# A change to a kernel

A Trainium2 kernel in Tile. Each change is traced through the code before it is run; then its result is given, and at the end why.

## The inputs

From the reference program:

~~~python
D_MODEL = 1024
BATCH = 1
SEQ = 256
DEPTH = 1
N_MIXERS = 2
MLSTM_HEADS = 4
MLSTM_DK = 128
MLSTM_DV = D_MODEL // MLSTM_HEADS
MLSTM_CHUNK = 128
QK_WIDTH = MLSTM_HEADS * MLSTM_DK
V_WIDTH = MLSTM_HEADS * MLSTM_DV
N_GATE_COLS = 4 * MLSTM_HEADS
MLSTM_IN_WIDTH = 2 * QK_WIDTH + 2 * V_WIDTH + N_GATE_COLS
FORGET_BIAS = 3.0
POOL_WINDOWS = (2, 4, 8, 16)
POOL_GROUPS = len(POOL_WINDOWS)
POOL_GROUP_WIDTH = D_MODEL // POOL_GROUPS
D_FF = 4 * D_MODEL
PLE_DIM = 256
N_MLSTM_LAYERS = (DEPTH + N_MIXERS - 1) // N_MIXERS
N_POOL_LAYERS = DEPTH // N_MIXERS
EPS = 1e-6
CHUNK = 64
Q_BLOCK = 128
FOX_HEADS = 8
FOX_HEAD_DIM = 64
FOX_WIDTH = FOX_HEADS * FOX_HEAD_DIM
RWKV_HEADS = 8
RWKV_HEAD_DIM = 64
RWKV_WIDTH = RWKV_HEADS * RWKV_HEAD_DIM
W_LORA = 64
A_LORA = 64
G_LORA = 128
GN_EPS = 64e-5
PEER_HEADS = 8
PEER_N_KEYS = 128
PEER_N_EXPERTS = PEER_N_KEYS * PEER_N_KEYS
PEER_HALF = 128
PEER_TOPK = 16
PEER_TOKEN_BLOCK = 128
DN_ALPHA = (2 * DEPTH) ** 0.25
LN_EPS = 1e-5
def setup_inputs(seed=0):
    out = dict(first_inputs(seed))
    for name, value in second_inputs(seed + 1).items():
        if name != "x":
            out[name + "_2"] = value
    return out
def setup_inputs(seed=0):
    import zlib
    import numpy as np
    out = dict(_drawn_inputs(seed))
    spreads = {}
    factors = {'norm_ple': 5.877,
     'ple_gate_b': 26.945,
     'fox_f_bias_2': 38.144,
     'rwkv_w2_2': 8.0,
     'rwkv_k_k_2': 37.732,
     'rwkv_k_a_2': 3.901,
     'rwkv_ln_g_2': 4.872,
     'rwkv_ln_b_2': 33.527,
     'ln1_b_2': 3.963,
     'ln2_b_2': 5.682}
    for name, (base, spread) in spreads.items():
        noise = np.random.default_rng([zlib.crc32(name.encode()), seed]).standard_normal(out[name].shape)
        drawn = base * np.exp(spread * noise) if base else spread * noise
        out[name] = __import__('jax').numpy.asarray(drawn.astype(out[name].dtype))
    for name, factor in factors.items():
        out[name] = (out[name] * factor).astype(out[name].dtype)
    return out
~~~

## The kernel

This version passes the check below. Parts that the changes do not touch are left out, as marked.

~~~python
import math
from contextlib import ExitStack
from itertools import chain
import concourse.bass as bass
import concourse.tile as tile
from concourse import mybir
from concourse._compat import with_exitstack
F = mybir.dt.float32
R = mybir.dt.float32r
BF = mybir.dt.bfloat16
I32 = mybir.dt.int32
U32 = mybir.dt.uint32
AF = mybir.ActivationFunctionType
OP = mybir.AluOpType
PSUM = bass.MemoryType.PSUM
S, D = 256, 1024
BIG = 1e30
MAN = {mybir.EngineType.DVE}
@with_exitstack
def block_kernel(ctx: ExitStack, tc: tile.TileContext, I, out):
    nc = tc.nc
    V, A, T, G = nc.vector, nc.scalar, nc.tensor, nc.gpsimd
# ... lines 23 to 31 stand in the diff
    xtp = xts.enter_context(tc.tile_pool(name="xtp", bufs=1, side="right"))
    psA = ctx.enter_context(tc.tile_pool(name="psA", bufs=4, space=PSUM))
    psB = ctx.enter_context(tc.tile_pool(name="psB", bufs=4, space=PSUM))
    rcx = ExitStack()
    rc = rcx.enter_context(tc.tile_pool(name="rwkv_c", bufs=1))
    b1 = ExitStack()
    res = b1.enter_context(tc.tile_pool(name="res", bufs=2))
    jkp = b1.enter_context(tc.tile_pool(name="jkp", bufs=1))
    def pa():
        return psA.tile([128, 512], F, tag="a", name="pa")
    def pb():
# ... lines 43 to 49 stand in the diff
        nc.sync.dma_start(out=x0[:, :, c * 512:(c + 1) * 512], in_=row_major(I["x"][0][:, c * 512:(c + 1) * 512]))
    x_load(0)
    jp = const.tile([128, 128], I32, name="jp")
    G.iota(jp, pattern=[[1, 128]], base=0, channel_multiplier=-1)
    def cmp_const(nm, src, val, op, pool=const):
        t = pool.tile([128, 128], F, name=nm)
        V.tensor_scalar(t, src, float(val), None, op0=op)
        return t
# ... lines 58 to 64 stand in the diff
                  ("mlstm_head_norm", 8), ("rwkv_mu_2", 14), ("rwkv_a0_2", 4),
                  ("rwkv_k_k_2", 4), ("rwkv_k_a_2", 4), ("rwkv_r_k_2", 4)):
        src = I[nm]
        if len(src.shape) == 2:
            src = src[0]
        G.dma_start(out=vecs_raw[r:r + n, :], in_=src.rearrange("(k p) -> k p", p=128))
        vec_rows[nm] = r
# ... lines 72 to 74 left out
    def row_const(nm, src1d, n, pool=const, **kw):
        t = pool.tile([128, n], F, name=nm, **kw)
        G.dma_start(out=t, in_=bcast(src1d, n))
        return t
    man0 = ExitStack()
    man0.enter_context(tc.manual_schedule(engines=MAN | {mybir.EngineType.Activation}))
    mix_ps = pb()
    T.matmul(mix_ps[:, :8], lhsT=mix_row, rhs=ident[:8, :8], start=True, stop=True)
    def warm(n):
        ps = pb()
        for _ in range(n):
            T.matmul(ps[:, :128], lhsT=ident, rhs=ident, start=True, stop=True)
    warm(4)
    mix_col = const.tile([128, 8], F, name="mix_col")
    V.tensor_copy(mix_col, mix_ps[:, :8])
    vecs = const.tile([128, 128], F, name="vecs")
    def vec(nm, k):
        if nm == "norm_mix":
            return mix_col[:, k:k + 1]
        c = vec_rows[nm] + k
        return vecs[:, c:c + 1]
    bg_bc = row_const("bg_bc", I["mlstm_b_gates"][0].rearrange("a b -> (a b)"), 16)
    pgb_bc = row_const("pgb_bc", I["ple_gate_b"][0], D, res, tag="row")
# ... lines 98 to 101 left out
    def rsqrt_steps(v, n):
        t = sm.tile([128, n], I32, tag=f"rq0_{n}", name="rq0")
        V.tensor_scalar(t, v.bitcast(I32), 1, None, op0=OP.logical_shift_right)
        yi = sm.tile([128, n], I32, tag=f"rq1_{n}", name="rq1")
        V.tensor_scalar(yi, t, -1.0, float(0x5F3759DF), op0=OP.mult, op1=OP.add)
        y = yi.bitcast(F)
        hv = sm.tile([128, n], F, tag=f"rq2_{n}", name="rq2")
        V.tensor_scalar(hv, v, -0.5, None, op0=OP.mult)
        for it in range(3):
            a = sm.tile([128, n], F, tag=f"rq3_{n}", name="rq3")
# ... lines 112 to 117 left out
            y2 = sm.tile([128, n], F, tag=f"rq4_{n}", name="rq4")
# ... lines 119 to 121 left out
    def rms_stats(h, eps=1e-6, n=D):
        ss = sm.tile([128, 2], F, tag="ss", name="ss")
        for t in range(2):
            junk = jkp.tile([128, D], BF, tag="junk", name="junk")
# ... lines 126 to 129 left out
    def to_T(h, tbs, gain, tag="xt", nk=8, pool=xtp, cs=None, lazy=False, bank=pb):
        x1 = pool.tile([128, nk, S], R, tag=tag + "1", name=tag + "1")
        x2 = pool.tile([128, nk, S], R, tag=tag + "2", name=tag + "2")
        def pair(k0, tbs=tbs):
# ... lines 134 to 140 left out
            if cs is not None:
                A.activation(out=x1[:, k0:k0 + 2, sl], in_=p3[:, :, sl], func=AF.Copy, scale=cs)
                V.scalar_tensor_tensor(x2[:, k0:k0 + 2, sl], p3[:, :, sl], cs,
                                       x1[:, k0:k0 + 2, sl].bitcast(F), op0=OP.mult, op1=OP.subtract)
            elif gain is None:
                A.activation(out=x1[:, k0:k0 + 2, sl], in_=p3[:, :, sl], func=AF.Copy)
                V.tensor_tensor(x2[:, k0:k0 + 2, sl], p3[:, :, sl],
                                x1[:, k0:k0 + 2, sl].bitcast(F), op=OP.subtract)
            else:
# ... lines 150 to 152 left out
                for k in range(2):
                    g = vec(gain, k0 + k)
                    V.scalar_tensor_tensor(x2[:, k0 + k, sl], p3[:, k, sl], g,
                                           x1[:, k0 + k, sl].bitcast(F), op0=OP.mult,
                                           op1=OP.subtract)
        if lazy:
            return x1, x2, pair
        for k0 in range(0, nk, 2):
            pair(k0)
        return x1, x2
    def wload(W, k0, kn, pieces, eng=None, tags=("w1", "w2")):
        cn = sum(n for _, n in pieces)
        raw = wraw.tile([128, WF], F, tag="raw", name="raw")
        ring, width = rings[turn[0] % len(rings)]
        turn[0] += 1
        w1, w2 = (ring.tile([128, width], R, tag=w, name="w") for w in tags)
        v = lambda a: a[:, :kn * cn].rearrange("p (k c) -> p k c", c=cn)
        o = 0
        for c0, n in pieces:
            nc.sync.dma_start(out=v(raw)[:, :, o:o + n],
                              in_=W[k0 * 128:(k0 + kn) * 128, c0:c0 + n].rearrange("(k p) c -> p k c", p=128))
            o += n
        A.activation(out=w1[:, :kn * cn], in_=raw[:, :kn * cn], func=AF.Copy)
        (eng or V).tensor_tensor(w2[:, :kn * cn], raw[:, :kn * cn], w1[:, :kn * cn].bitcast(F), op=OP.subtract)
        return v(w1), v(w2)
# ... lines 178 to 182 left out
    def gemm(W, pieces, xt, jobs, nk=8, pair=None, order=None):
        x1, x2 = xt
        cn = sum(n for _, n in pieces)
        kc = min(nk, WF // cn)
        first = {j[1]: n for n, j in reversed(list(enumerate(jobs)))}
        last = {j[1]: n for n, j in enumerate(jobs)}
        order = order or range(0, nk, kc)
        if pair is not None:
            pair(order[0])
        for n, k0 in enumerate(order):
            kn = min(kc, nk - k0)
            w1, w2 = wload(W, k0, kn, pieces)
            if pair is not None and n + 1 < len(order):
                pair(order[n + 1])
            for kk in range(kn):
                k = k0 + kk
                for n, (o, bank, t, a, b) in enumerate(jobs):
                    st = k == order[0] and first[bank] == n
                    en = k == order[-1] + kn - 1 and last[bank] == n
                    if t is None:
                        a, e = a if isinstance(a, tuple) else (a, min(a + 128, cn))
                        mm3(o, (w1[:, kk, a:e], w2[:, kk, a:e]), (x1[:, k, :b], x2[:, k, :b]), st, en)
                    else:
                        ts = slice(t * 128, (t + 1) * 128)
                        mm3(o, (x1[:, k, ts], x2[:, k, ts]), (w1[:, kk, a:b], w2[:, kk, a:b]), st, en)
# ... lines 208 to 211 left out
    def split_gemm(xt, load, between):
        ps, ws = [pa(), pa()], []
        for t in range(2):
            for m in range(4):
                if t == 0:
                    ws.append(load(m))
# ... lines 218 to 222 left out
    def feat_gemm(W, pieces, xt, bank=None):
        nb = sum(n for _, n in pieces) // 128
        ps = [(bank or pa)() for _ in range((nb + 1) // 2)]
# ... lines 226 to 228 left out
    def row_bc(col2, nm):
# ... lines 230 to 233 left out
        o = jkp.tile([128, S], F, tag="rowbc", name=nm, bufs=2)
        V.tensor_copy(o, ps[:, :S])
        return o
    def logsig(src, n, m):
        ab = sm.tile([128, n, m], F, tag="ls0", name="ls0", bufs=1)
        V.scalar_tensor_tensor(ab, src, -1.0, src, op0=OP.mult, op1=OP.max)
        e = sm.tile([128, n, m], F, tag="ls1", name="ls1", bufs=1)
        A.activation(out=e, in_=ab, func=AF.Exp, scale=-1.0)
        l = sm.tile([128, n, m], F, tag="ls2", name="ls2", bufs=1)
        A.activation(out=l, in_=e, func=AF.Ln, bias=1.0)
        o = sm.tile([128, n, m], F, tag="ls3", name="ls3", bufs=1)
        V.scalar_tensor_tensor(o, src, 0.0, l, op0=OP.min, op1=OP.subtract)
        return o
    w_in = I["mlstm_w_in"][0]
    H = 4
    mx = ExitStack()
    mp = mx.enter_context(tc.tile_pool(name="mlstm", bufs=1))
    mw = mx.enter_context(tc.tile_pool(name="mlstm_w", bufs=2))
    gTp = pb()
    ops = [pa(), pa()]
    x1, x2, pair = to_T(x0, (0, 1), "norm_mix", lazy=True)
    xt = x1, x2
    def first_pair(k0):
        if k0 == 2:
            x_load(1)
        pair(k0)
    gemm(w_in, ((2560, 528),), xt,
         [(ops[t], t, t, 0, 512) for t in range(2)] + [(gTp[:16, :S], 2, None, 512, S)], pair=first_pair)
    rstd = rms_stats(x0)
    man0.close()
    rbc = row_bc(rstd, "rbc")
    vec_ps = pb()
    T.transpose(vec_ps[:, :128], vecs_raw, ident)
    V.tensor_copy(vecs, vec_ps[:, :128])
    gT = mp.tile([16, S], F, name="gT")
    A.activation(out=gT, in_=gTp[:16, :S], func=AF.Copy)
# ... lines 270 to 280 stand in the diff
    for t in range(2):
        V.scalar_tensor_tensor(gt[:, t], gps[:, t * 16:(t + 1) * 16], rstd[:, t:t + 1], bg_bc,
                               op0=OP.mult, op1=OP.add)
    so = mp.tile([128, 2, D], F, name="so")
# ... lines 285 to 296 left out
    for t in range(2):
        for d in range(2):
# ... lines 299 to 303 left out
            T.matmul(o, lhsT=tri if d == 0 else low, rhs=lo[:, t], start=not full, stop=True)
# ... lines 305 to 312 left out
    for t in range(2):
        o = grp[:8, t * 128:(t + 1) * 128]
        T.matmul(o, lhsT=gp[:, t, 0], rhs=ident, start=True, stop=False)
        T.matmul(o, lhsT=gp[:, 1 - t, 1], rhs=anti, start=False, stop=True)
# ... lines 317 to 333 left out
    for t in range(2):
        T.matmul(mbp[:, t * 4:(t + 1) * 4], lhsT=anti, rhs=mt[:, 1 - t, 4:8], start=True, stop=True)
# ... lines 336 to 433 left out
    x1, x2, pair = to_T(h1, (0, 1), "norm_mlp", lazy=True, bank=pa)
    xt = x1, x2
    for c in range(2):
        ps = tok_gemm(I["mlstm_w_out"][0], c * 512, ht, order=(4, 6, 0, 2),
                      pair=lambda k0: hpair(k0) if c == 0 and k0 < 4 else None)
# ... lines 439 to 446 left out
    with tc.tile_pool(name="mlp", bufs=2) as lp:
# ... lines 448 to 472 left out
        for b in range(7):
            xi = lp.tile([128, 128], I32, name="xi", bufs=1)
            xj = lp.tile([128, 128], I32, name="xj", bufs=1)
# ... lines 476 to 481 left out
            V.tensor_scalar(xg, xj, 0.0, None, op0=OP.is_equal)
            if b == 0:
                l0 = lp.tile([128, 128], F, name="l0", bufs=1)
                V.scalar_tensor_tensor(l0, xf, 1.0, xg, op0=OP.is_equal, op1=OP.mult)
            else:
                V.scalar_tensor_tensor(lvl[:, b], xf, 1.0, xg, op0=OP.is_equal, op1=OP.mult)
# ... lines 488 to 495 left out
        di = lp.tile([128, 129], I32, name="di", bufs=1)
# ... lines 497 to 502 left out
        for n0 in range(0, 32, 4):
# ... lines 504 to 506 left out
            for k in range(4):
                w1, w2 = wload(I["mlp_w2"][0], n0 + k, 1, ((0, D),))
                for t in range(2):
                    ts = slice(t * 128, (t + 1) * 128)
                    for c in range(2):
                        cs = slice(c * 512, (c + 1) * 512)
                        mm3(acc[t][c], (s1[:, k, ts], s2[:, k, ts]), (w1[:, 0, cs], w2[:, 0, cs]),
                            n0 + k == 0, n0 + k == 31)
        h2 = res.tile([128, 2, D], F, tag="h", name="h2")
# ... lines 516 to 519 left out
    ALPHA = 2.0 ** 0.25
    nf_bc = row_const("nf_bc", I["norm_final"], D, res, tag="row")
    xa = xap.tile([128, 2, D], F, name="xa")
    plx = ExitStack()
    lp = plx.enter_context(tc.tile_pool(name="ple", bufs=1))
    pr = lp.tile([128, 2, 256], F, name="pr")
    nc.sync.dma_start(out=pr, in_=row_major(I["p"][0, 0]))
    p1, p2 = to_T(pr, (0, 1), None, tag="pt", nk=2, pool=lp)
    pw = lp.tile([128, 2, D], F, name="pw")
    for c in range(2):
        ps = tok_gemm(I["ple_w"][0], c * 512, (p1, p2), nk=2, bank=pb)
        for t in range(2):
            A.activation(out=pw[:, t, c * 512:(c + 1) * 512], in_=ps[t], func=AF.Copy)
    xt = to_T(h2, (0, 1), "norm_ple", bank=pa)
    rstd = rms_stats(h2)
    fvx, wszx = ExitStack(), ExitStack()
    fv = fvx.enter_context(tc.tile_pool(name="fox_v", bufs=1, side="right"))
    vF = fv.tile([128, 2, 512], F, name="vF")
    rings[:] = rings * 3 + [(wszx.enter_context(tc.tile_pool(name="wsz", bufs=2, side="right")), D)] * 2
    turn[0] = 0
    h3 = res.tile([128, 2, D], F, tag="h", name="h3")
    Wg = I["ple_gate_w"][0]
    nfs = lp.tile([128, D], F, name="nfs")
    A.activation(out=nfs, in_=nf_bc, func=AF.Copy, scale=ALPHA * math.sqrt(D))
    ss = sm.tile([128, 2, 2], F, tag="ss4", name="ss4")
    def gated(t, c, ps):
# ... lines 546 to 553 left out
        junk = jkp.tile([128, D], BF, tag="junk", name="junk")
        A.activation(out=junk[:, :512], in_=h3[:, t, cs], func=AF.Square, accum_out=ss[:, t, c:c + 1])
        yield
    def normed(t, ps):
        yield from gated(t, 1, ps)
        v = sm.tile([128, 1], F, tag="lnv", name="lnv")
        V.scalar_tensor_tensor(v, ss[:, t, 0:1], D * 1e-6, ss[:, t, 1:2], op0=OP.add, op1=OP.add)
# ... lines 561 to 566 left out
    for t, ps in enumerate(tok_gemm(Wg, 0, xt)):
        for _ in gated(t, 0, ps):
            pass
    man0 = ExitStack()
    man0.enter_context(tc.manual_schedule(engines=MAN))
    values_w, norms = [], []
    def norm_next(t, n=1):
        for _ in range(n):
            next(norms[t], None)
    def chained(t, ps):
        norms.append(normed(t, ps))
        if t == 0:
            values_w.append(wload(I["w_in_2"][0], 0, 2, ((1024, 512),)))
# ... lines 580 to 584 left out
    W2 = I["w_in_2"][0]
    x1, x2, pair = to_T(xa, (0, 1), None, cs=1.0 / ALPHA, lazy=True)
    xt = x1, x2
    for k0 in range(0, 8, 2):
        pair(k0, (0,))
        norm_next(1)
    def values_load(m):
        if m:
            values_w.append(wload(W2, 2 * m, 2, ((1024, 512),), G if m < 3 else V))
        return values_w[m]
    def values(t, ps):
        A.activation(out=vF[:, t], in_=ps, func=AF.Copy)
        if t == 0:
            norm_next(1, 9)
            for k0 in range(0, 8, 2):
                pair(k0, (1,))
    split_gemm(xt, values_load, values)
    man0.close()
    wszx.close()
    rings[:] = rings[:1]
    plx.close()
    b1.close()
    mid = ExitStack()
    m2 = mid.enter_context(tc.tile_pool(name="mid", bufs=1))
    yf1 = m2.tile([128, 4, S], R, name="yf1")
    yf2 = m2.tile([128, 4, S], R, name="yf2")
    yr = [[m2.tile([128, 4, 128], R, name=f"yr{t}{i}") for i in range(2)] for t in range(2)]
    sgp = mid.enter_context(tc.tile_pool(name="sgp", bufs=1))
    mixp = ExitStack()
    rp = mixp.enter_context(tc.tile_pool(name="rwkv", bufs=1))
    rwx = ExitStack()
    rw = rwx.enter_context(tc.tile_pool(name="rwkv_f", bufs=1))
    RB = 1544
    lo_raw = rw.tile([128, 512], F, name="lo_raw")
    A.dma_start(out=lo_raw[0:64], in_=I["rwkv_w2_2"][0])
    A.dma_start(out=lo_raw[64:128], in_=I["rwkv_a2_2"][0])
    g2 = rp.tile([128, 512], F, name="g2")
    A.dma_start(out=g2, in_=I["rwkv_g2_2"][0])
    w0_bc = rw.tile([128, 512], F, tag="vT", name="w0_bc")
    A.dma_start(out=w0_bc, in_=bcast(I["rwkv_w0_2"][0], 512))
    lng = rp.tile([128, 512], F, name="lng")
    A.dma_start(out=lng, in_=bcast(I["rwkv_ln_g_2"][0], 512))
    lnb = rp.tile([128, 512], F, name="lnb")
    A.dma_start(out=lnb, in_=bcast(I["rwkv_ln_b_2"][0], 512))
# ... lines 629 to 631 left out
    fT = fv.tile([8, S], F, name="fT")
    fb = fv.tile([8, 1], F, name="fb")
    A.dma_start(out=fb, in_=I["fox_f_bias_2"][0].rearrange("(p o) -> p o", o=1))
    def shifted(dst, c0):
        n = dst.shape[1]
# ... lines 637 to 735 left out
    fw = foxp.enter_context(tc.tile_pool(name="fox_w", bufs=2))
# ... lines 737 to 771 left out
    for f in range(4):
        yps = pb()
        for h in (2 * f, 2 * f + 1):
# ... lines 775 to 781 left out
            nm = fw.tile([128, 2], F, tag="nm", name="nm")
# ... lines 783 to 807 left out
    rl_ = mixp.enter_context(tc.tile_pool(name="rwkv_l", bufs=2))
# ... lines 809 to 895 left out
    def finish(g, c, yp, pa):
# ... lines 897 to 901 left out
        st = sm.tile([128, 4, 6], F, tag="gst", name="gst")
        ag = sm.tile([128, 4, 2], F, tag="gag", name="gag")
        for h in range(4):
            V.bn_stats(out=st[:, h], in_=yp[:, cols(h)])
        for h in range(4):
            V.bn_aggr(out=ag[:, h], in_=st[:, h:h + 1])
        va = sm.tile([128, 4], F, tag="gva", name="gva")
# ... lines 909 to 926 left out
    sg = sgp.tile([128, 2, 2, D], F, name="sg")
    for c in range(4):
        ps = tok_gemm(W2, 3336 + c * 512, xt)
        for t in range(2):
            A.activation(out=sg[:, t, c // 2, (c % 2) * 512:(c % 2) * 512 + 512], in_=ps[t], func=AF.Sigmoid)
    xts.close()
    rings.append((wst.enter_context(tc.tile_pool(name="wsx", bufs=3, side="right")), D))
    def pieces(W, c0, nk):
        return [wload(W, k0, 2, ((c0, 512),)) for k0 in range(0, nk, 2)]
    def tile_gemm(ws, x12, order):
        o = pa()
        for k in order:
            w1, w2 = ws[k // 2]
            mm3(o, (x12[0][:, k], x12[1][:, k]), (w1[:, k % 2], w2[:, k % 2]), k == order[0], k == order[-1])
        return o
    for _ in build(0):
        pass
    more1 = build(1)
    for n, _ in enumerate(inverse(0)):
        if n >= 2 and n % 2 == 0:
            next(more1, None)
    for _ in more1:
        pass
    for n, _ in enumerate(inverse(1)):
# ... lines 951 to 956 left out
    for c in range(2):
        cs = slice(c * 512, (c + 1) * 512)
        ps = tok_gemm(I["p_fox_2"][0], c * 512, (yf1, yf2), nk=4)
        for t in range(2):
            V.tensor_tensor(sg[:, t, 0, cs], ps[t], sg[:, t, 0, cs], op=OP.mult)
    wp = [pieces(I["p_rwkv_2"][0], c * 512, 4) for c in range(2)]
    mixp.close()
    rings[:] = [rings[(turn[0] + i) % 2] for i in range(2)]
    rings.append((wst.enter_context(tc.tile_pool(name="wsy", bufs=2, side="right")), D))
    rings0 = list(rings)
# ... lines 967 to 976 stand in the diff
            T.transpose(ps[:, k * 128:(k + 1) * 128], src[:, (4 * c + k) * 128:(4 * c + k + 1) * 128], ident)
        return ps.rearrange("p (k t) -> p k t", k=4)
    wo = [pieces(I["w_o_2"][0], 0, 8)]
    mT = []
    for t in range(2):
        h1_, h2_ = [stp_.tile([128, 8, 128], R, tag="st", name=f"st{i}") for i in range(2)]
        mT.append((h1_, h2_))
# ... lines 984 to 992 left out
    mid.close()
    rcx.close()
    pe_ = ctx.enter_context(tc.tile_pool(name="peer", bufs=1))
    late = ExitStack()
    ub = ctx.enter_context(tc.tile_pool(name="ub", bufs=6))
    tk = late.enter_context(tc.tile_pool(name="topk", bufs=1))
    wo.append([wload(I["w_o_2"][0], 0, 2, ((512, 512),))])
    rings[:] = [(ub, D)]
# ... lines 1001 to 1008 stand in the diff
    G.iota(io, pattern=[[1, 128]], base=0, channel_multiplier=0, allow_small_or_imprecise_dtypes=True)
    idx_u, idx_v, ex_all, gate_all, hd_all, sc_all, c_all, tr_all = ({} for _ in range(8))
    for t in range(2):
        idx_u[t] = pe_.tile([128, 128], I32, name=f"idxu{t}")
        idx_v[t] = pe_.tile([128, 128], I32, name=f"idxv{t}")
        ex_all[t] = pe_.tile([128, 2, 128], F, name=f"ex{t}")
        gate_all[t] = pe_.tile([128, 128], F, name=f"gate{t}")
        hd_all[t] = pe_.tile([128, 128], F, name=f"hd{t}")
        c_all[t] = pe_.tile([128, 128], F, name=f"c{t}")
# ... lines 1018 to 1022 left out
    for j in range(2):
        nc.sync.dma_start(out=skr[:, 8 * j:8 * j + 8], in_=I["peer_sub_keys_2"][0, 4 * j:4 * j + 4].rearrange("h s k d -> k (h s) d"))
# ... lines 1025 to 1030 left out
    Wq = I["peer_w_q_2"][0]
    wq = {}
    def wq_load(c, tiles):
        for n, w in enumerate(tiles):
            wq[c, n] = w[:, :1024].rearrange("p (k c) -> p k c", k=2)
            nc.sync.dma_start(out=wq[c, n], in_=Wq[n * 256:(n + 1) * 256, c * 512:(c + 1) * 512].rearrange("(k p) c -> p k c", p=128))
    def query(h, t):
        ps = pa()
        for k in range(8):
            for j in range(2):
                w = wq[h // 2, k // 2][:, k % 2, (h % 2) * 256 + j * 128:(h % 2) * 256 + (j + 1) * 128]
                T.matmul(ps[:, j * 128:(j + 1) * 128], lhsT=w, rhs=xF[:, k, t * 128:(t + 1) * 128],
# ... lines 1043 to 1052 left out
    x2 = xa
# ... lines 1054 to 1058 left out
    def first_norm(t):
        ag = sm.tile([128, 2], F, tag="bnag", name="bnag", bufs=2)
        V.bn_aggr(out=ag, in_=bst[:, t])
        v = sm.tile([128, 1], F, tag="lnv", name="lnv")
        V.tensor_scalar(v, ag[:, 1:2], 1e-5, None, op0=OP.add)
        yield
        if t == 0:
            nm = sm.tile([128, 1], F, tag="nmu", name="nmu", bufs=2)
            V.tensor_scalar(nm, ag[:, 0:1], -1.0, None, op0=OP.mult)
        for c in range(2):
            z = xa[:, t, c * 512:(c + 1) * 512]
            g = ln["ln1_g_2"][:, c * 512:(c + 1) * 512]
            if t == 0 and c == 0:
                A.activation(out=z, in_=z, func=AF.Identity, bias=nm)
# ... lines 1073 to 1078 left out
        for c in range(2):
            z = xa[:, t, c * 512:(c + 1) * 512]
            V.scalar_tensor_tensor(z, z, rs, ln["ln1_b_2"][:, c * 512:(c + 1) * 512], op0=OP.mult, op1=OP.add)
            yield from range(3 if t else 0)
            A.activation(out=xF[:, 4 * c:4 * c + 4, t * 128:(t + 1) * 128], in_=half_T(xa[:, t], c), func=AF.Copy)
            yield
    rings = rings0
    wq_load(0, [wraw.tile([128, WF], F, tag="raw", name="raw") for _ in range(4)])
    man = ctx.enter_context(ExitStack())
    man.enter_context(tc.manual_schedule(engines=MAN))
    for c in range(2):
        add_half(0, c, tile_gemm(wo[c], mT[0], range(8)))
# ... lines 1091 to 1101 stand in the diff
        pass
    def top8(rows):
        for src, vals, idx in rows:
            V.max(out=vals[:, 0:8], in_=src)
# ... lines 1106 to 1109 left out
    def next8(rows):
        rest = {}
        for i, (src, vals, idx) in enumerate(rows):
            rest[i] = tk.tile([128, src.shape[-1]], F, tag=f"rest{src.shape[-1]}", name="rest", bufs=2)
            V.match_replace(out=rest[i], in_to_replace=vals[:, 0:8], in_values=src, imm_value=-3.0e38)
            yield
        for i, (src, vals, idx) in enumerate(rows):
            V.max(out=vals[:, 8:16], in_=rest[i])
            yield
        for i, (src, vals, idx) in enumerate(rows):
            V.max_index(out=idx[:, 8:16], in_max=vals[:, 8:16], in_values=rest[i])
            yield
    ready = set()
# ... lines 1123 to 1132 left out
    def experts(t, h0, nh, bp, tif, a, b, w):
# ... lines 1134 to 1145 left out
        for j in range(2):
            V.tensor_tensor(oh[j].rearrange("p (m a) -> p m a", a=w), pf[:, j, :, None].to_broadcast([128, nh * n, w]),
                            io[:, None, 0:w].to_broadcast([128, nh * n, w]), op=OP.is_equal)
# ... lines 1149 to 1155 left out
        ex = ex_all[t][:, :, cs]
# ... lines 1157 to 1159 left out
        V.scalar_tensor_tensor(idx_u[t][:, cs], ex[:, 0], 128.0, ex[:, 1], op0=OP.mult, op1=OP.add)
        yield
    def select(t, h0, nh, early=False):
# ... lines 1163 to 1169 left out
        for h in range(nh):
            rows = [(sc[:, h0 + h, j], tv[:, h, j], ti[:, h, j]) for j in range(2)]
            yield from top8(rows)
            if early:
                tif = tk.tile([128, 1, 2, 8], F, tag="tif8", name="tif8")
                V.tensor_copy(tif, ti[:, :, :, :8])
                yield from top8(best(candidates(tv, 1, 8)))
                yield from experts(t, h0, 1, bp, tif, 0, 8, 8)
                yield
            yield from next8(rows)
# ... lines 1180 to 1183 left out
        yield from top8(best(cand))
        yield from next8(best(cand))
        nm = tk.tile([128, 2], F, tag="nm", name="nm")[:, :nh]
        V.tensor_scalar(nm, bs[:, :, 0], -1.0, None, op0=OP.mult)
        su = tk.tile([128, 2], F, tag="su", name="su")[:, :nh]
        gate = gate_all[t][:, hs].rearrange("p (h k) -> p h k", h=nh)
        for h in range(nh):
            A.activation(out=gate[:, h], in_=bs[:, h], func=AF.Exp, bias=nm[:, h:h + 1], accum_out=su[:, h:h + 1])
        yield from experts(t, h0, nh, bp, tif, 8 if early else 0, 16, 16)
        ready.update((t, h0 + h) for h in range(nh))
        V.tensor_scalar(idx_v[t][:, hs], idx_u[t][:, hs], 2.0, 1.0, op0=OP.mult, op1=OP.add)
        V.reciprocal(out=su, in_=su)
        yield
# ... lines 1197 to 1208 stand in the diff
                             in_offset=bass.IndirectOffsetOnAxis(ap=idx[:, s:s + 1], axis=0))
    def u_mm(t, s):
        u = u_tile(t, s)
        gather(u, utab, idx_u[t], s)
# ... lines 1213 to 1219 stand in the diff
            for k in range(4):
                T.transpose(ps[:, k * 128:(k + 1) * 128], u[:, (k0 + k) * 128:(k0 + k + 1) * 128], ident)
            A.activation(out=uT[:, k0:k0 + 4], in_=ps.rearrange("p (k t) -> p k t", k=4), func=AF.Copy)
        o = pa()
        for k in range(8):
            T.matmul(o[:, :128], lhsT=uT[:, k], rhs=xT[:, k], start=k == 0, stop=k == 7)
        return o
    def u_diag(o, t, s):
        jk = ub.tile([128, D], BF, tag="jk", name="jk", bufs=1)
        V.scalar_tensor_tensor(jk[:, :128], o[:, :128], 1.0, ident, op0=OP.mult, op1=OP.mult,
                               accum_out=hd_all[t][:, s:s + 1])
    def u_dot(t, s):
        u = u_tile(t, s)
        gather(u, utab, idx_u[t], s)
# ... lines 1234 to 1240 stand in the diff
        A.activation(out=tr_all[t][:n, i], in_=ps[:n, :128], func=AF.Copy, scale=-1.0 if i == 1 else 1.0)
    def weights(t, a, b):
        c_ = c_all[t][:, a:b]
        A.activation(out=c_, in_=hd_all[t][:, a:b], func=AF.Gelu)
        V.tensor_tensor(c_, c_, gate_all[t][:, a:b], op=OP.mult)
    def spread_low(t, q):
        g = AT[t][:, q * 4:q * 4 + 4]
        for n in range(4):
            A.activation(out=g[:, n], in_=io, func=AF.Square, bias=tr_all[t][:, 1, q * 4 + n:q * 4 + n + 1])
        A.activation(out=g, in_=g, func=AF.Relu, scale=-1.0, bias=1.0)
    def spread(t, q, ns=128):
        g = AT[t][:, q * 4:q * 4 + 4]
        ps = pb()
        for i in range(4):
            n = q * 4 + i
            e1 = gt_.tile([128, 128], F, tag="e1", name="e1")[:ns]
            V.tensor_scalar(e1, io[:ns], tr_all[t][:ns, 0, n:n + 1], tr_all[t][:ns, 2, n:n + 1],
                            op0=OP.is_equal, op1=OP.mult)
            T.matmul(ps[:, i * 128:(i + 1) * 128], lhsT=g[:ns, i], rhs=e1, start=True, stop=True)
# ... lines 1260 to 1271 stand in the diff
        gather(v, vhalf, idx_v[1], s)
# ... lines 1273 to 1279 stand in the diff
        for _ in range(n):
            next(gen, None)
    def paced(gen, steps, n):
        for i in range(n):
            advance(gen, steps * (i + 1) // n - steps * i // n)
            yield
    ONE, TWO = 31, 47
# ... lines 1287 to 1297 stand in the diff
        if n == 40:
            add_half(1, 0, o1[0])
    add_half(1, 1, o1[1])
    qs = others()
    s1 = select(0, 1, 1)
# ... lines 1303 to 1310 stand in the diff
            u_dot(0, n)
        if n in due:
# ... lines 1313 to 1337 stand in the diff
    def spread_next(f, it, t, *a):
        q = next(it, None)
        if q is not None:
            f(t, q, *a)
    hs_, hb = {}, iter(range(64))
    def hload():
        b = next(hb, None)
        if b is None:
# ... lines 1346 to 1355 stand in the diff
    def hdense():
        b = next(hn, None)
        if b is None:
            return False
        hload()
        w = hs_.pop(b)
        for i in range(2):
            n = b * 2 + i
            T.matmul(acc2, lhsT=AT[0][:, :, n], rhs=w[:, i], start=n == 0, stop=n == 127)
# ... lines 1365 to 1372 stand in the diff
        assert (1, n // 16) in ready
        if n in MMS1:
            due[n + 3] = (u_mm(1, n), 1, n)
        else:
            u_dot(1, n)
        if n in due:
            u_diag(*due.pop(n))
# ... lines 1380 to 1392 stand in the diff
            advance(s2, 1000)
            late.close()
            vd = ctx.enter_context(tc.tile_pool(name="vd", bufs=1))
            for nm in ("ln2_g_2", "ln2_b_2"):
                ln[nm] = row_const(nm, I[nm][0], D, vd, bufs=1)
            second.clear()
            secx.close()
            at1 = ctx.enter_context(tc.tile_pool(name="at1", bufs=1, side="right"))
# ... lines 1401 to 1420 stand in the diff
    wt = {}
    def vload(b):
        w = ub.tile([128, D], R, tag="u", name="w").bitcast(F)
        wt[b] = w.rearrange("p (b c) -> p b c", b=2)
        nc.sync.dma_start(out=wt[b], in_=vtab[b * 256:(b + 1) * 256, 0:512].rearrange("(b p) c -> p b c", p=128))
    def dense(t, b):
# ... lines 1427 to 1442 stand in the diff
        s = next(vq, None)
        if s is not None:
            ahead.append((s, v_load(s)))
        if not ahead:
            return False
        s, v = ahead.pop(0)
        v_add(s, v)
        left[0] -= 1
# ... lines 1451 to 1458 stand in the diff
    def low_half(t):
        z = x2[:, t, :512]
        if t == 0:
# ... lines 1462 to 1465 left out
        V.bn_stats(out=st[:, t, 0], in_=z)
        yield
    def last_norm(t):
        z = x2[:, t]
        ag = sm.tile([128, 2], F, tag="bnag", name="bnag", bufs=2)
        V.bn_aggr(out=ag, in_=st[:, t])
        v = sm.tile([128, 1], F, tag="lnv", name="lnv")
        V.tensor_scalar(v, ag[:, 1:2], 1e-5, None, op0=OP.add)
        nm = sm.tile([128, 1], F, tag="nmu", name="nmu", bufs=2)
        V.tensor_scalar(nm, ag[:, 0:1], -1.0, None, op0=OP.mult)
        for c in range(2):
            cs = slice(c * 512, c * 512 + 512)
            if t and c:
                V.scalar_tensor_tensor(z[:, cs], z[:, cs], ag[:, 0:1], ln["ln2_g_2"][:, cs], op0=OP.subtract, op1=OP.mult)
            else:
                A.activation(out=z[:, cs], in_=z[:, cs], func=AF.Identity, bias=nm)
                G.tensor_tensor(z[:, cs], z[:, cs], ln["ln2_g_2"][:, cs], op=OP.mult)
# ... lines 1483 to 1485 left out
        for c in range(2):
            cs = slice(c * 512, c * 512 + 512)
            if t:
                V.scalar_tensor_tensor(z[:, cs], z[:, cs], rs, ln["ln2_b_2"][:, cs], op0=OP.mult, op1=OP.add)
            else:
                A.activation(out=z[:, cs], in_=z[:, cs], func=AF.Copy, scale=rs)
                G.tensor_tensor(z[:, cs], z[:, cs], ln["ln2_b_2"][:, cs], op=OP.add)
# ... lines 1493 to 1499 stand in the diff
                vload(i)
        for t in range(2):
            if t == 0 or b < 58:
                dense(t, b)
                dense(t, b + 1)
        if b < 62:
            for _ in range((b // 2 + 1) * VN // 31 - b // 2 * VN // 31):
                v_next()
    for b in range(58, 64):
        dense(1, b)
    while v_next():
        if left[0] < END:
            advance(end)
    advance(end, 1000)
    for _ in chain(low_half(1), last_norm(1)):
        pass
    man.close()
_INS = ["x", "p", "norm_mix", "norm_mlp", "norm_ple", "norm_final", "mlstm_w_in", "mlstm_b_gates",
# ... lines 1518 to 1520 left out
        "p_rwkv_2", "w_o_2", "ln1_g_2", "ln1_b_2", "peer_w_q_2", "peer_sub_keys_2", "peer_u_2",
        "peer_v_2", "ln2_g_2", "ln2_b_2"]
_OUT = ((1, S, D), "float32")
def kernel(**inputs):
# ... lines 1525 to 1527 left out
    from concourse import mybir as _mybir
    from concourse.bass_utils import run_bass_kernel_spmd as _run
    nc = _bacc.Bacc("TRN2", target_bir_lowering=False, num_devices=1)
    arrays, args = {}, {}
    for name in _INS:
        a = _np.ascontiguousarray(inputs[name])
        arrays[f"in_{name}_dram"] = a
        args[name] = nc.dram_tensor(f"in_{name}_dram", a.shape, _mybir.dt.from_np(a.dtype), kind="ExternalInput").ap()
# ... lines 1536 to 1540 left out
~~~

## The check

Each version is built for the chip and then run in the instruction-level simulator with its race detector on. The run must end, and the outputs must be finite and agree with the reference within bounds. A version can fail by a data race, a semaphore race, a deadlock, NaN or inf, wrong values, a read of memory that it has not written, or a refusal by the build. The simulator fills memory that was never written with NaN and refuses most reads of bytes that still belong to an earlier tile. Tile gives a tile its slot at its first write; tiles of one tag take their slots in the order in which the code first writes them, while other ready work may be reordered; a deadlock over slots is found when the kernel is built.

## Change 1, to the kernel above

~~~diff
--- before.py
+++ after.py
@@ -23,9 +23,9 @@
     fixed = ctx.enter_context(tc.tile_pool(name="fixed", bufs=1))
     xap = ctx.enter_context(tc.tile_pool(name="xap", bufs=1))
     wst, xts = ExitStack(), ExitStack()
-    const = wst.enter_context(tc.tile_pool(name="const", bufs=1, side="right"))
-    sm = wst.enter_context(tc.tile_pool(name="sm", bufs=4, side="right"))
-    wraw = wst.enter_context(tc.tile_pool(name="wraw", bufs=4, side="right"))
+    const = ctx.enter_context(tc.tile_pool(name="const", bufs=1, side="right"))
+    sm = ctx.enter_context(tc.tile_pool(name="sm", bufs=4, side="right"))
+    wraw = ctx.enter_context(tc.tile_pool(name="wraw", bufs=4, side="right"))
     WF = 1056
     rings = [(wst.enter_context(tc.tile_pool(name="wsp", bufs=3, side="right")), WF)]
     turn = [0]
@@ -43,7 +43,7 @@
         return psB.tile([128, 512], F, tag="b", name="pb")
     def row_major(ap):
         return ap.rearrange("(t p) d -> p t d", p=128)
-    mix_row = const.tile([8, 128], F, name="mix_row")
+    mix_row = jkp.tile([8, 128], F, name="mix_row")
     nc.sync.dma_start(out=mix_row, in_=I["norm_mix"][0].rearrange("(k p) -> k p", p=128))
     x0 = res.tile([128, 2, D], F, tag="h", name="x0")
     def x_load(c):
@@ -58,7 +58,7 @@
     ident = fixed.tile([128, 128], F, name="ident")
     G.tensor_scalar(ident, jp, 0.0, None, op0=OP.is_equal)
     vec_rows = {}
-    vecs_raw = const.tile([128, 128], F, name="vecs_raw")
+    vecs_raw = jkp.tile([128, 128], F, name="vecs_raw")
     V.memset(vecs_raw, 0.0)
     r = 0
     for nm, n in (("norm_mlp", 8), ("norm_ple", 8), ("norm_final", 8),
@@ -270,11 +270,11 @@
     gps = pb()
     for t in range(2):
         T.transpose(gps[:, t * 16:(t + 1) * 16], gT[:, t * 128:(t + 1) * 128], ident[:16, :16])
-    js = const.tile([128, 128], I32, name="js")
+    js = jkp.tile([128, 128], I32, name="js")
     G.iota(js, pattern=[[1, 128]], base=0, channel_multiplier=1)
-    anti = cmp_const("anti", js, 127, OP.is_equal)
+    anti = cmp_const("anti", js, 127, OP.is_equal, jkp)
     tri = cmp_const("tri", jp, 0, OP.is_ge)
-    low = cmp_const("low", jp, 0, OP.is_le)
+    low = cmp_const("low", jp, 0, OP.is_le, jkp)
     ones = const.tile([128, 128], F, name="ones")
     V.memset(ones, 1.0)
     gt = mp.tile([128, 2, 16], F, name="gt")
@@ -967,10 +967,6 @@
     rings[:] = [rings[i] for i in (0, 1, 2, 0, 2)]
     turn[0] = 0
     stp_ = wst.enter_context(tc.tile_pool(name="stage", bufs=4, side="right"))
-    lnp = wst.enter_context(tc.tile_pool(name="ln1", bufs=1, side="right"))
-    ln = {}
-    for nm in ("ln1_g_2", "ln1_b_2"):
-        ln[nm] = row_const(nm, I[nm][0], D, lnp)
     def half_T(src, c):
         ps = pb()
         for k in range(4):
@@ -1001,8 +997,13 @@
     wo[1] += [wload(I["w_o_2"][0], k0, 2, ((512, 512),), tags=("u", "u")) for k0 in (2, 4, 6)]
     qx = ExitStack()
     qp = qx.enter_context(tc.tile_pool(name="query", bufs=1))
-    xF = stp_.tile([128, 8, S], F, name="xF", bufs=1)
-    MMS = (*range(2, 48, 3), *range(50, 124, 4))
+    xfx = ExitStack()
+    xfp = xfx.enter_context(tc.tile_pool(name="xfp", bufs=1))
+    ln = {}
+    for nm in ("ln1_g_2", "ln1_b_2"):
+        ln[nm] = row_const(nm, I[nm][0], D, xfp)
+    xF = xfp.tile([128, 8, S], F, name="xF")
+    MMS = (*range(2, 48, 3), *range(50, 86, 3), *range(88, 124, 6))
     utab, vtab = I["peer_u_2"][0], I["peer_v_2"][0]
     vhalf = vtab.rearrange("e (a d) -> (e a) d", a=2)
     io = pe_.tile([128, 128], F, name="io")
@@ -1091,11 +1092,15 @@
     o1 = [tile_gemm(wo[0], mT[1], range(8))]
     for _ in first_norm(0):
         pass
-    for c in range(1, 4):
-        wq_load(c, [r.tile([128, n], R, tag=w, name="raw").bitcast(F) for r, n in rings[:2] for w in ("w1", "w2")])
     for _ in query(0, 0):
         pass
     o1.append(tile_gemm(wo[1], mT[1], (*range(2, 8), 0, 1)))
+    wst.close()
+    at0 = ctx.enter_context(tc.tile_pool(name="at0", bufs=1, side="right")).tile([128, 128, 128], F, name="AT0")
+    for c in range(1, 4):
+        wq_load(c, [at0[:, n * 8:n * 8 + 8].rearrange("p a b -> p (a b)") for n in range(4 * c - 4, 4 * c)])
+    uxx = ExitStack()
+    ux = uxx.enter_context(tc.tile_pool(name="ux", bufs=3))
     for h in (2, 4, 6):
         keys(h)
     for _ in chain(*(query(h, 0) for h in range(1, 4))):
@@ -1197,12 +1202,10 @@
         V.tensor_tensor(gate, gate, su[:, :, None].to_broadcast([128, nh, 16]), op=OP.mult)
         yield
     def u_tile(t, s):
-        if t and second and s % 15 >= 6:
-            return second[0].tile([128, D], F, tag="u", name="ust", bufs=9)
-        if t == 0 and s % 12 >= 10:
-            return rings[2][0].tile([128, D], R, tag="w2", name="ust").bitcast(F)
-        if t == 0 and s % 12 >= 6:
-            return stp_.tile([128, 8, 128], R, tag="st", name="ust").bitcast(F).rearrange("p k t -> p (k t)")
+        if t and second and s % 7 >= 3:
+            return second[0].tile([128, D], F, tag="u", name="ust", bufs=8)
+        if t == 0 and s % 3 == 2:
+            return ux.tile([128, D], F, tag="u", name="ust")
         return ub.tile([128, D], R, tag="u", name="u").bitcast(F)
     def gather(dst, tab, idx, s):
         G.indirect_dma_start(out=dst, out_offset=None, in_=tab,
@@ -1213,7 +1216,7 @@
         if t:
             uT, xT = second[0].tile([128, D], F, tag="uT", name="uT", bufs=2), second[1]
         else:
-            uT, xT = rings[2][0].tile([128, D], R, tag="w1", name="uT").bitcast(F), xF[:, :, :128]
+            uT, xT = ux.tile([128, D], F, tag="uT", name="uT", bufs=2), xF[:, :, :128]
         uT = uT.rearrange("p (k t) -> p k t", k=8)
         for k0 in range(0, 8, 4):
             ps = pb()
@@ -1234,7 +1237,6 @@
         jk = ub.tile([128, D], BF, tag="jk", name="jk", bufs=1)
         V.scalar_tensor_tensor(jk, u, 1.0, x2[:, t], op0=OP.mult, op1=OP.mult,
                                accum_out=hd_all[t][:, s:s + 1])
-    LS = 112
     def slots_T(t, a, i, n=128):
         ps = pb()
         T.transpose(ps[:n, :128], a, ident)
@@ -1260,12 +1262,8 @@
         A.activation(out=g, in_=ps.rearrange("p (t i) -> p t i", t=4), func=AF.Copy)
     vts = {}
     def v_load(s):
-        if s >= LS:
-            v = hw.tile([128, D], F, tag="h", name="v")
-            gather(v, vtab, idx_u[1], s)
-            return v
         if not vts:
-            w = hw.tile([128, D], F, tag="h", name="v")
+            w = h_tile("v")
             vts[1], v = w[:, 512:], w[:, :512]
         else:
             v = vts.pop(1)
@@ -1273,7 +1271,7 @@
         return v
     def v_add(s, v):
         c_ = c_all[1][:, s:s + 1]
-        z = x2[:, 1] if s >= LS else x2[:, 1, 512:]
+        z = x2[:, 1, 512:]
         V.scalar_tensor_tensor(z, v, c_, z, op0=OP.mult, op1=OP.add)
     second = []
     def advance(gen, n=1):
@@ -1287,11 +1285,11 @@
     def others():
         for h in range(4, 8):
             for _ in query(h, 0):
-                yield from pause(6)
+                yield from pause(4)
         yield from first_norm(1)
         for h in range(8):
             for _ in query(h, 1):
-                yield from pause(4)
+                yield from pause(1)
     def pause(n):
         yield from range(n)
     for n, _ in enumerate(select(0, 0, 1, True)):
@@ -1303,8 +1301,15 @@
     s2 = chain(select(0, 2, 1), select(0, 3, 1), *(select(0, h, 2) for h in (4, 6)), select(1, 0, 2))
     later = chain(paced(s1, ONE, 9), paced(s2, 2 * ONE, 24), paced(s2, TWO, 22), paced(s2, 2 * TWO, 58))
     due = {}
+    L0 = 88
+    AT = [at0]
+    low0 = iter([*range(24, 32), *range(24)])
     for n in range(128):
         assert (0, n // 16) in ready
+        if n == L0 - 1:
+            assert (0, 7) in ready
+            for i in range(2):
+                slots_T(0, ex_all[0][:, i], i)
         if n in MMS:
             due[n + 3] = (u_mm(0, n), 0, n)
         else:
@@ -1313,25 +1318,26 @@
             u_diag(*due.pop(n))
         advance(qs)
         advance(later)
-    assert not due
+        if n >= L0:
+            for _ in range((n - L0) * 32 // (128 - L0), (n - L0 + 1) * 32 // (128 - L0)):
+                spread_low(0, next(low0))
+    assert not due and next(low0, None) is None
     advance(s2, 1000)
     advance(qs, 1000)
+    uxx.close()
+    xfx.close()
     qx.close()
-    wst.close()
-    at0 = ctx.enter_context(tc.tile_pool(name="at0", bufs=1, side="right"))
     gt_ = ctx.enter_context(tc.tile_pool(name="onehot", bufs=6, side="right"))
-    hw = ctx.enter_context(tc.tile_pool(name="hw", bufs=5, side="right"))
-    sm = ctx.enter_context(tc.tile_pool(name="sm2", bufs=2, side="right"))
+    def h_tile(name):
+        return wraw.tile([128, WF], F, tag="raw", name=name)[:, :D]
     secx = ExitStack()
     sec = secx.enter_context(tc.tile_pool(name="sec", bufs=1, side="right"))
-    AT = [at0.tile([128, 128, 128], F, name="AT0")]
     xF1 = sec.tile([128, 8, 128], F, name="xF1")
     for c in range(2):
         A.activation(out=xF1[:, 4 * c:4 * c + 4], in_=half_T(x2[:, 1], c), func=AF.Copy)
     second += [sec, xF1]
     weights(0, 0, 128)
-    for i, a in enumerate((ex_all[0][:, 0], ex_all[0][:, 1], c_all[0])):
-        slots_T(0, a, i)
+    slots_T(0, c_all[0], 2)
     acc2 = pa()
     low1, high1 = iter(range(32)), iter(range(32))
     SP = 2
@@ -1346,10 +1352,10 @@
             return
         if late_h:
             w = ub.tile([128, D], R, tag="u", name="wh").bitcast(F)
-        elif second and b % 7 >= 5:
+        elif second and b % 6 >= 4:
             w = sec.tile([128, D], F, tag="h", name="wh", bufs=2)
         else:
-            w = hw.tile([128, D], F, tag="h", name="wh")
+            w = h_tile("wh")
         hs_[b] = w.rearrange("p (b c) -> p b c", b=2)
         nc.sync.dma_start(out=hs_[b], in_=vtab[b * 256:(b + 1) * 256, 512:].rearrange("(b p) c -> p b c", p=128))
     hn = iter(range(64))
@@ -1365,8 +1371,8 @@
         return True
     late_h = []
     s2 = chain(*(select(1, h, 2) for h in (2, 4, 6)))
-    SEL, LOW, HN = 83, 56, 58
-    H1, H2 = 30, 22
+    SEL, LOW, HN = 83, 36, 38
+    H1 = 48
     MMS1 = range(1, LOW, 2)
     later = chain(paced(s2, TWO, 18), paced(s2, 2 * TWO, SEL - 18))
     for n in range(128):
@@ -1380,13 +1386,12 @@
         if n < SEL:
             advance(later)
         for q in range(n * 32 // LOW, min((n + 1) * 32 // LOW, 32)):
-            spread_low(0, q)
             spread(0, q)
-        if n == LOW - 8:
+        if n == LOW - 10:
             for _ in range(6):
                 hload()
-        if HN <= n < LS + 2:
-            m, k = LS + 2 - HN, n - HN
+        if n >= HN:
+            m, k = 128 - HN, n - HN
             for _ in range(k * H1 // m, (k + 1) * H1 // m):
                 hdense()
         if n == SEL:
@@ -1401,20 +1406,9 @@
             AT.append(at1.tile([128, 128, 128], F, name="AT1"))
             for i in range(2):
                 slots_T(1, ex_all[1][:, i], i)
-        if SEL < n < LS:
-            for _ in range((n - SEL) * 32 // (LS - 1 - SEL) - (n - SEL - 1) * 32 // (LS - 1 - SEL)):
+        if n > SEL:
+            for _ in range((n - SEL - 1) * 32 // (127 - SEL), (n - SEL) * 32 // (127 - SEL)):
                 spread_next(spread_low, low1, 1)
-        if n == LS:
-            weights(1, 0, LS)
-        if n == LS + 1:
-            slots_T(1, c_all[1][:, :LS], 2, LS)
-        if n >= LS + 2:
-            m, k = 126 - LS, n - LS - 2
-            for _ in range(k * H2 // m, (k + 1) * H2 // m):
-                hdense()
-        if n >= LS + 3:
-            for _ in range(SP):
-                spread_next(spread, high1, 1, LS)
     assert next(low1, None) is None and not due
     late_h.append(1)
     acc = [pa(), pa()]
@@ -1427,16 +1421,11 @@
         for i in range(2):
             n = b * 2 + i
             T.matmul(acc[t], lhsT=AT[t][:, :, n], rhs=wt[b][:, i], start=n == 0, stop=n == 127)
+    weights(1, 0, 128)
     A.activation(out=x2[:, 1], in_=x2[:, 1], func=AF.Copy, scale=ALPHA)
-    weights(1, LS, 128)
-    while hdense():
-        spread_next(spread, high1, 1, LS)
-    assert next(high1, None) is None
-    vq = iter([*range(48), *range(LS, 128), *range(48, LS)])
+    vq = iter(range(128))
     ahead = [(s, v_load(s)) for s in [next(vq) for _ in range(6)]]
-    PRE = 6
-    for b in range(PRE):
-        vload(b)
+    slots_T(1, c_all[1], 2)
     st = pe_.tile([128, 2, 2, 6], F, name="st")
     left = [128]
     def v_next():
@@ -1451,8 +1440,17 @@
         if not left[0]:
             V.bn_stats(out=st[:, 1, 1], in_=x2[:, 1, 512:])
         return True
-    for _ in range(16):
+    PRE = 6
+    for q in high1:
+        spread(1, q)
+        if q % 2 == 0:
+            hdense()
+        if q >= 4:
+            v_next()
+    while hdense():
         v_next()
+    for b in range(PRE):
+        vload(b)
     V.scalar_tensor_tensor(x2[:, 0, 512:], x2[:, 0, 512:], ALPHA, acc2, op0=OP.mult, op1=OP.add)
     V.bn_stats(out=st[:, 0, 1], in_=x2[:, 0, 512:])
     o2 = out[0].rearrange("(t p) d -> t p d", p=128)
@@ -1493,7 +1491,7 @@
             nc.sync.dma_start(out=o2[t][:, cs], in_=z[:, cs])
     end = chain(low_half(0), last_norm(0))
     END = 10
-    VN = 112
+    VN = left[0]
     for b in range(0, 64, 2):
         for i in (b, b + 1):
             if i >= PRE:
~~~

### Trace

1. Hunks in order.
 - Pools const, sm, wraw move from `wst` to `ctx` (right side).
 - mix_row, vecs_raw, js, anti, low move from const to jkp.
 - The ln1 pool goes. `xfp` (left) now holds both ln1 rows and xF, and MMS changes.
 - `wst.close()` is earlier. at0 opens before the wq loads, and chunks 1 to 3 of wq live in at0 rows. A pool `ux` opens.
 - u_tile and u_mm take ux. LS is gone, so v_load and v_add handle half rows only. Pauses become 4 and 1.
 - The first loop gains slots_T at n=87 and spread_low(0) from n=89.
 - hw and sm2 go; h_tile uses wraw. sec bufs are 8, and H1, HN, LOW change.
 - spread_low(1) is repaced over n=84..127. The tail interleaves spread(1), hdense, v_next. VN is left[0].

2. Pool nesting. Right: const, sm, wraw, then wsp, wsx, wsy, stage, all in `wst`. The close leaves wraw on top and at0 follows. Later come onehot and sec; `secx.close()` precedes at1. Left: peer, ub, topk, query, xfp, ux, closed as `uxx`, `xfx`, `qx`, then `late`. Both sides are last-in first-out.

3. jkp tiles. It is created before `mix_row = jkp.tile`, and the printed uses of vecs_raw, anti and low are in the mLSTM part, before `b1.close()`. Whether a left-out line uses anti or low later is not visible.

4. Does anything still need `wst` memory after the early close? mT and wo are last read by `o1.append(tile_gemm(wo[1], ...))`, one line earlier. wq[0] is in wraw, which stays. xF and ln1 are in xfp, and u_tile no longer names stp_ or rings. Skr and the body of keys are left out.

5. wq in at0. c=1 takes rows 0..31, c=2 rows 32..63, c=3 rows 64..95. Each slice is 8*128 = 1024 floats, as `w[:, :1024]` needs. spread_low(0,q) writes rows 4q..4q+3 in the order 24..31, 0..23. Could it overwrite wq before a query is emitted? At n the emitted total is (n-87)*32//40. It reaches 8 at n=97 (rows 96..127, never wq) and 9 at n=99 (12*32//40=9), which is q=0. q=8 is the 17th, at n=109 (22*32//40=17), and q=16 the 25th, at n=119 (32*32//40=25).

6. Queries by then: let a query yield Y times. The four t=0 queries cost 16Y advances, first_norm(1) about a dozen, the eight t=1 queries 8Y. Y is in left-out lines, but the old pause of 6 had to place queries 6 and 7 (24Y advances) before their select, which had to be ready by n=96, so Y is at most about 3. Then all ends near 24*3+12 = 84, before 99. Even Y=4 has heads 0..5 emitted at 100 advances and the rest near 108, before 119. The writes stay behind the reads in program order and the tile's access history orders them.

7. `assert (0, 7) in ready` at n=87. 87 advances of `later` are 9+24+22+32. The s2 steps are 62+47+(94*32//58=51) = 160. The four t=0 selects in s2 are paced for 31+31+47+47 = 156, and ready is set before the last two yields. Of the visible yields, a further head adds 10 plus 5. So ex_all[0] is complete when slots_T reads it. select(1,0,2) begins by n=85, with t=1 queries 0 and 1 already emitted. The low0 count is 32 at n=127, which closes the second assert.

8. due: MMS is 2..47, 50..83 by 3, 88..118 by 6, and the last due is 121. Two results overlap at spacing 3, plus a query bank, in four psA banks. A further query would only delay a matmul until u_diag, and u_diag does not need that matmul.

9. Second loop. spread(0,q): n=0 none, n=1 q 0, n=35 q 31, then empty; all low parts exist. hdense starts at 38. Six loads at n=26 use wraw slots 0..3 and two sec slots. The seventh load reuses block 0's slot, with its reader emitted just after. The load waits on the sync queue; the matmul does not need it. No cycle.

10. `secx.close()` at n=83: 46*48//90 = 24 blocks consumed, blocks 24..29 outstanding, and 28 and 29 are in sec. The first AT1 write is at n=85 (2*32//44=1), while block 28 is read at n=92 (55*48//90=29) and 29 at n=94. Is this a race or a deadlock? A tile's release depends on all its accessors, later ones included, so AT1's write waits. The readers need only AT[0], acc2 and loaded data; ACT and PE are not in the manual set `MAN`, and the DVE dots up to there need nothing from AT1. The old version also left one such block: 13 consumed, block 13 (13%7=6) in sec; there its reader preceded the write. The new case is riskier but has no cycle.

11. After SEL the loads use four wraw slots with six outstanding, so block b+6 waits for b+2, whose data and matmuls come earlier in the chain. It drains.

12. Tail. low1: 44 trips give 32. v_load tiles V0..V3 take the slots of blocks 50..53. v_add(0) at q=4 needs hdense(50), emitted at q=4; v_add(2) at q=6 needs 51; v_add(4) at q=8 needs 52; v_add(6) at q=10 needs 53. Each precedes. Sixteen hdense calls cover 48..63. Then vload fills six ub slots.

13. Arithmetic. All 128 slots of token tile 1 go through AT[1] for columns 0..511 and through v_add for 512..1023. x2[:,1] is scaled by ALPHA once, first. q=4..31 gives 28 v_next, so VN=100, and 31 trips sum to 100. bn_stats fires at zero. weights(1,0,128) comes after every hd column, and slots_T(1,c,2) before spread(1).

14. Space, query phase. Old: wsp 25344, wsx 24576, wsy 16384, stage 16384, xF 8192, ln1 8192 = 99072. New: at0 65536, xfp 16384, ux 20480 = 102400. The growth of 3328 less 2560 from const is 768 B. With AT1: wraw 16896, at0 and at1 131072, onehot 3072 = 151040 plus const and sm, against 154624 plus sm2 before. The left side is about 54 KB. Const and sm would need to stay near 7.5 KB; the printed parts suggest about 6 KB, but the exact sum is not printed.

15. Forecast: no ordering fault follows from the printed lines. The riskiest access is the AT1 write over blocks 28 and 29, closed by the release depending on all accessors; the next is at0 over wq, closed by the counts of step 6. Space, and a left-out late use of low or anti, are the residual risks. It should pass.

Verdict before the run: it passes the check (chance of passing: 77 in 100).

### Result

The version passed the check.

## Why change 1 passed

A near version was refused by the build:

~~~text
ValueError: Not enough space for pool "rwkv_l" with 58 kb per partition, max_allocated=0 in MemoryType.SB. There was 43.40625 kb per partition left
  Pool allocated at kernel.py:816
  line 1540, in kernel: block_kernel(tc, args, out)
~~~

From that version to this one (the hunks that bear on the fault; 11 others are left out):

~~~diff
--- before.py
+++ after.py
@@ -24,18 +24,9 @@
     xap = ctx.enter_context(tc.tile_pool(name="xap", bufs=1))
     wst, xts = ExitStack(), ExitStack()
-    at0 = ctx.enter_context(tc.tile_pool(name="at0", bufs=1, side="right")).tile([128, 16, D], F, name="AT0")
-    class Slots:
-        def __init__(self, **tags):
-            self.tags = {t: list(n) for t, n in tags.items()}
-        def tile(self, shape, dt, tag, name=None):
-            n = self.tags[tag].pop(0)
-            self.tags[tag].append(n)
-            a = at0[:, n, :shape[1]]
-            return a if dt == F else a.bitcast(dt)
-    const = wst.enter_context(tc.tile_pool(name="const", bufs=1, side="right"))
-    sm = wst.enter_context(tc.tile_pool(name="sm", bufs=4, side="right"))
-    wraw = Slots(raw=range(4))
-    WF = D
-    rings = [(Slots(w1=range(4, 7), w2=range(7, 10)), WF)]
+    const = ctx.enter_context(tc.tile_pool(name="const", bufs=1, side="right"))
+    sm = ctx.enter_context(tc.tile_pool(name="sm", bufs=4, side="right"))
+    wraw = ctx.enter_context(tc.tile_pool(name="wraw", bufs=4, side="right"))
+    WF = 1056
+    rings = [(wst.enter_context(tc.tile_pool(name="wsp", bufs=3, side="right")), WF)]
     turn = [0]
     xtp = xts.enter_context(tc.tile_pool(name="xtp", bufs=1, side="right"))
@@ -53,5 +44,5 @@
     def row_major(ap):
         return ap.rearrange("(t p) d -> p t d", p=128)
-    mix_row = const.tile([8, 128], F, name="mix_row")
+    mix_row = jkp.tile([8, 128], F, name="mix_row")
     nc.sync.dma_start(out=mix_row, in_=I["norm_mix"][0].rearrange("(k p) -> k p", p=128))
     x0 = res.tile([128, 2, D], F, tag="h", name="x0")
@@ -68,5 +59,5 @@
     G.tensor_scalar(ident, jp, 0.0, None, op0=OP.is_equal)
     vec_rows = {}
-    vecs_raw = const.tile([128, 128], F, name="vecs_raw")
+    vecs_raw = jkp.tile([128, 128], F, name="vecs_raw")
     V.memset(vecs_raw, 0.0)
     r = 0
@@ -280,9 +271,9 @@
     for t in range(2):
         T.transpose(gps[:, t * 16:(t + 1) * 16], gT[:, t * 128:(t + 1) * 128], ident[:16, :16])
-    js = const.tile([128, 128], I32, name="js")
+    js = jkp.tile([128, 128], I32, name="js")
     G.iota(js, pattern=[[1, 128]], base=0, channel_multiplier=1)
-    anti = cmp_const("anti", js, 127, OP.is_equal)
+    anti = cmp_const("anti", js, 127, OP.is_equal, jkp)
     tri = cmp_const("tri", jp, 0, OP.is_ge)
-    low = cmp_const("low", jp, 0, OP.is_le)
+    low = cmp_const("low", jp, 0, OP.is_le, jkp)
     ones = const.tile([128, 128], F, name="ones")
     V.memset(ones, 1.0)
@@ -542,8 +533,8 @@
     xt = to_T(h2, (0, 1), "norm_ple", bank=pa)
     rstd = rms_stats(h2)
-    fvx = ExitStack()
+    fvx, wszx = ExitStack(), ExitStack()
     fv = fvx.enter_context(tc.tile_pool(name="fox_v", bufs=1, side="right"))
-    vF = at0[:, 15].rearrange("p (t c) -> p t c", t=2)
-    rings[:] = rings * 3 + [(Slots(w1=(10, 11), w2=(13, 14)), D)] * 2
+    vF = fv.tile([128, 2, 512], F, name="vF")
+    rings[:] = rings * 3 + [(wszx.enter_context(tc.tile_pool(name="wsz", bufs=2, side="right")), D)] * 2
     turn[0] = 0
     h3 = res.tile([128, 2, D], F, tag="h", name="h3")
@@ -610,4 +601,5 @@
     split_gemm(xt, values_load, values)
     man0.close()
+    wszx.close()
     rings[:] = rings[:1]
     plx.close()
@@ -1100,9 +1093,13 @@
     for _ in first_norm(0):
         pass
-    for c in range(1, 4):
-        wq_load(c, [r.tile([128, n], R, tag=w, name="raw").bitcast(F) for r, n in rings[:2] for w in ("w1", "w2")])
     for _ in query(0, 0):
         pass
     o1.append(tile_gemm(wo[1], mT[1], (*range(2, 8), 0, 1)))
+    wst.close()
+    at0 = ctx.enter_context(tc.tile_pool(name="at0", bufs=1, side="right")).tile([128, 128, 128], F, name="AT0")
+    for c in range(1, 4):
+        wq_load(c, [at0[:, n * 8:n * 8 + 8].rearrange("p a b -> p (a b)") for n in range(4 * c - 4, 4 * c)])
+    uxx = ExitStack()
+    ux = uxx.enter_context(tc.tile_pool(name="ux", bufs=3))
     for h in (2, 4, 6):
         keys(h)
~~~

The pool that found no room is the left-side pool `rwkv_l`. In the near version `at0`, `[128, 16, D]` fp32 or 65,536 B per partition, was opened at kernel start. It had to carry `wraw`, the first ring and `vF` as slots, and its unused rows stayed reserved. The build asked for 58 KB with 43.40625 left, 14.59375 short.

In this version the same phase holds `wraw` 16,896 B, `wsp` 25,344 B and, if its pool is still open, `vF` 4,096 B. `wsz` is gone through `wszx.close()`. That is 46,336 B, so 19,200 B (18.75 KB) less, which alone covers the shortage. Moving five 512 B tiles from const to `jkp`, closed by `b1.close()`, saves 2.5 KB more: about 64.66 KB against 58.

The keeping lines are `wst.close()` followed by `at0 = ctx.enter_context(...)`, after the RWKV pools are closed. The capacity rule comes from the message. The later risk, wq chunks lying in `at0`, is met in two parts: `low0` starts at 24..31, whose rows hold no chunk, and by step 6's count the queries that read each chunk are emitted before q=0, 8 and 16 overwrite it.

On a chip. No chip run of this version is shown, and a pass in the simulator leaves that open.

The trace in hindsight. The forecast was right. Steps 4 to 6 and 10 decided it: last reads before the early close, wq before `spread_low`, AT1's write over blocks 28 and 29.
Step 11 is false in part: "block b+6 waits for b+2". Blocks 28 and 29 sit in `sec`, so 30 to 33 wait for 24 to 27 (b itself); b+2 holds from 34 to 53. No cycle follows either way.
Step 9's "hdense starts at 38" is one early: the branch opens at n=38, but the first call falls at n=39 (2*48//90=1). Nothing rests on it.
Step 14 recounts to 99,072, 102,400, 151,040 and 154,624, but its "about 54 KB" and "about 6 KB" are estimates that the printed lines cover only in part. It never sums the `rwkv_l` phase, where the near version broke.
Steps 3, 6 and 7 lean on left-out lines (late use of anti or low, query and select yields). The result settles those and the space doubt.

To carry over. When a large buffer is moved or made to host smaller ones, sum each phase in which it is open, not only the phase that uses it. Where it hosts operands, count the last read of each row against its first overwrite.
